# A change to a kernel

A Trainium2 kernel in raw Bass. Each change is traced through the code before it is run; then its result is given, and at the end why.

## The inputs

From the reference program:

~~~python
D_MODEL = 1024
BATCH = 1
SEQ = 256
DEPTH = 1
DEC_BATCH = 8
DEC_SEQ = 1
PAST_LEN = 256
PAGE_SIZE = 128
HEAD_DIM = 64
NSA_HEADS = 8
NSA_KV_HEADS = 2
NSA_GROUP = NSA_HEADS // NSA_KV_HEADS
CMP_BLOCK = 32
CMP_STRIDE = 16
CMP_HIDDEN = 256
SEL_BLOCK = 64
N_SEL = 8
WINDOW = 512
NSA_Q_BLOCK = 64
MOBA_HEADS = 8
MOBA_BLOCK = 256
MOBA_TOPK = 3
MOBA_Q_BLOCK = 32
N_EXPERTS = 32
TOP_K = 4
D_FF = D_MODEL
SWIGLU_LIMIT = 7.0
SWIGLU_ALPHA = 1.702
MOE_BLOCK = 128
ROPE_THETA = 10000.0
EPS = 1e-6
NEG = -1e30
POS_BIG = 1e30
kernel_name = 'nsa_moba_gated_hybrid_moe_step'
~~~

The reference program's inputs, by name, type and shape:

~~~text
x_prompt: float32 [1, 256, 1024]
x_sample: float32 [8, 1, 1024]
cache_nsa_cmp_k: float32 [20, 128, 2, 64]
cache_nsa_cmp_v: float32 [20, 128, 2, 64]
cache_nsa_sel_k: float32 [20, 128, 2, 64]
cache_nsa_sel_v: float32 [20, 128, 2, 64]
cache_nsa_win_k: float32 [8, 256, 2, 64]
cache_nsa_win_v: float32 [8, 256, 2, 64]
cache_moba_k: float32 [20, 128, 8, 64]
cache_moba_v: float32 [20, 128, 8, 64]
page_table: int32 [8, 2]
norm_attn: float32 [1024]
w_in: float32 [1024, 4888]
g_qa: float32 [64]
g_ka: float32 [3, 64]
g_kc: float32 [64]
cmp_pos_k: float32 [32, 64]
cmp_w1_k: float32 [2048, 256]
cmp_w2_k: float32 [256, 64]
cmp_pos_v: float32 [32, 64]
cmp_w1_v: float32 [2048, 256]
cmp_w2_v: float32 [256, 64]
g_qb: float32 [64]
g_kb: float32 [64]
w_up_a: float32 [512, 1024]
w_up_b: float32 [512, 1024]
w_out: float32 [1024, 1024]
norm_ffn: float32 [1024]
w_router: float32 [1024, 32]
b_router: float32 [32]
w_gu: float32 [32, 1024, 2048]
b_gu: float32 [32, 2048]
w_down: float32 [32, 1024, 1024]
b_down: float32 [32, 1024]
~~~

## The kernel

This version passes the check below. Parts that the changes do not touch are left out, as marked.

~~~python
from contextlib import ExitStack
import numpy as np
import concourse.bass as bass
from concourse import mybir
F32 = mybir.dt.float32
I32 = mybir.dt.int32
BF16 = mybir.dt.bfloat16
U32 = mybir.dt.uint32
ALU = mybir.AluOpType
ACT = mybir.ActivationFunctionType
X = mybir.AxisListType.X
P = 128
D = 1024
KC = D // P
SEQ = 256
DB = 8
TOK = SEQ + DB
NT = 3
# ... lines 19 to 25 left out
KVA = NSA_G * HD
NC = 15
CST_R = 16
HID = 256
NEXP, TOPK = 32, 4
# ... lines 31 to 45 left out
def constants():
    p = np.arange(P)
    parts = {}
    parts["ident"] = np.eye(P)
    pos = np.zeros((P, NT))
    pos[:, 0], pos[:, 1], pos[:, 2] = p, p + P, SEQ
    half = HD // 2
    inv = (np.float32(10000.0) ** (-np.arange(half, dtype=np.float32) / np.float32(half))).astype(np.float32)
    ang = pos.astype(np.float32)[:, :, None] * inv
    cos, sin = np.cos(ang.astype(np.float32)), np.sin(ang.astype(np.float32))
    parts["cos"] = np.concatenate([cos, cos], -1)
    parts["sin"] = np.concatenate([-sin, sin], -1)
    parts["causal"] = np.concatenate([np.zeros((P, P)), np.where(p[None, :] > p[:, None], BIG, 0.0)], 1)
# ... lines 59 to 71 stand in the diff
    rz = np.zeros((P, 4, P))
    for j in range(4):
        rz[np.arange(NC), j, 32 * j + np.arange(NC)] = 1.0
# ... lines 75 to 77 left out
    passes = np.arange(PASSES)
# ... lines 79 to 81 left out
    parts["twice_place"] = np.broadcast_to((np.arange(NEXP) == TWICE)[None, :], (P, NEXP))
# ... lines 83 to 93 left out
    at, cols = {}, 0
    for name, a in parts.items():
        n = int(np.prod(a.shape[1:]))
        at[name] = (cols, a.shape[1:])
        cols += n
    packed = np.concatenate([np.asarray(a, np.float32).reshape(P, -1) for a in parts.values()], 1)
    return at, np.ascontiguousarray(packed, dtype=np.float32)
def build(nc, t, const_at, const_w):
    ctx = ExitStack()
    with ctx:
        total = 57040
        arena = ctx.enter_context(nc.sbuf_tensor("arena", [P, total], F32))
        banks = ctx.enter_context(nc.psum_tensor("banks", [P, 8, 512], F32))
# ... lines 107 to 109 left out
        def settle(ins):
            ins.then_inc(dve_chain, 1)
            chained[0] += 1
            nc.vector.wait_ge(dve_chain, chained[0])
        taken = [0]
        def at(offset, *dims):
            n = int(np.prod(dims))
            assert offset + n <= total, (offset, n)
            v = arena[:, offset:offset + n]
            if len(dims) == 1:
                return v
            names = "abcd"[:len(dims)]
            return v.rearrange(f"p ({' '.join(names)}) -> p {' '.join(names)}",
                               **{k: d for k, d in zip(names[1:], dims[1:])})
# ... lines 124 to 135 left out
        blk_at = region(2 * 1536 + 1536)
        v_sel, v_win = take(NT, KVA), take(NT, KVA)
        v_moba = take(NT, 512)
        g_nsa = take(NT, 24)
        qaT, qbT, kbT = take(4, TOK), take(4, TOK), take(4, TOK)
        ksT, kwT = take(TOK), take(TOK)
        kcT = take(NC + 120)
# ... lines 143 to 149 left out
        def const(name):
            c, shape = const_at[name]
            v = cst[:, c:c + int(np.prod(shape))]
            if len(shape) == 2:
                v = v.rearrange("p (a b) -> p a b", b=shape[1])
            return v
        ident, cos, sin = const("ident"), const("cos"), const("sin")
# ... lines 157 to 167 left out
        PAIR = 1536
# ... lines 169 to 178 left out
        def load_item(eng, n):
            s, item = n % RING, items[n]
            if item == "up_a":
                for g in range(NSA_G):
                    dst = ring[64 * g:64 * g + 64, s, :].rearrange("p (c n) -> p c n", c=4)
                    eng.dma_start(dst, up_a[g]).then_inc(ring_in[s], 16)
            elif isinstance(item, tuple):
                _, names, pair = item
                for x in range(2):
                    b, dst = 2 * pair + x, ring[:, s, PAIR * x:PAIR * x + PAIR]
                    for g in range(N_PAGES):
                        page = eng.value_load(pages[0:1, 2 * b + g:2 * b + g + 1], min_val=0, max_val=t["cache_moba_k"].shape[0] - 1)
                        eng.dma_start(dst[:, P * g:P * g + P], t[names[0]][page].rearrange("p h d -> p (h d)")).then_inc(ring_in[s], 16)
                        eng.dma_start(dst[:, 512 + 512 * g:1024 + 512 * g], t[names[2]][page].rearrange("p h d -> p (h d)")).then_inc(ring_in[s], 16)
                    eng.dma_start(dst[:, 256:512].rearrange("p (t n) -> p t n", t=2),
                                  t[names[1]][b].rearrange("(t p) h d -> p t (h d)", p=P)).then_inc(ring_in[s], 16)
            else:
                dst, src = item(s)
                eng.dma_start(dst, src).then_inc(ring_in[s], 16)
# ... lines 198 to 212 left out
        def store(eng, dst, src, group):
            if group not in stored:
                stored[group], store_count[group] = sem(f"stored_{group}"), 0
            eng.dma_start(dst, src).then_inc(stored[group], 16)
# ... lines 217 to 234 left out
        def tiles(row, w=512):
# ... lines 236 to 238 left out
        K_CMP, K_WIN, Q_A, Q_B, K_B, V_B = range(6)
# ... lines 240 to 257 left out
        hidden = [at(d_at + 3240 + 540 * i, 2, NSA_G, 9 * NC) for i in range(2)]
# ... lines 259 to 262 left out
        q_own = at(d_at + 5384, 4, 32)
        own_done, own_summed = sem("own_done"), sem("own_summed")
        cmp_jobs = [(0, q) for q in range(1, 9)] + [(1, q) for q in range(1, 4)] + [(0, 0)] + [(1, q) for q in range(4, 9)] + [(1, 0)]
# ... lines 266 to 278 stand in the diff
        q_stored, q_in, m_scored = sem("q_stored"), [sem(f"q_in{i}") for i in range(2)], sem("m_scored")
        key_products, moba_cols = at(out_at + 448, 2, 512), at(out_at + 1728, 8, 32)
        def query_rows(n, x):
# ... lines 282 to 284 left out
        q_spread, k_turned, k_out, qk_done = sem("q_spread"), sem("k_turned"), [sem("k_out_act"), sem("k_out_dve")], sem("qk_done")
        gate_e, gate_done, gate_rows, d_min, d_exp = (sem("d_" + x) for x in ("ge", "gd", "gr", "min", "exp"))
        d_prob, d_turned, d_kept, pv_done, o_out, o_turned, o_kept = (sem("d_" + x) for x in ("prob", "turned", "kept", "pv", "oout", "oturned", "okept"))
# ... lines 288 to 369 left out
        def load_run(eng, piece, e, k, slot):
            runs = slot_runs(slot)
            first = sum(r.shape[1] for r in runs[:k])
            eng.dma_start(runs[k], rows_of(piece, e)[:, first:first + runs[k].shape[1]]).then_inc(landing(slot)[0], 16)
        def load_piece(eng, piece, e, slot=None):
# ... lines 375 to 379 left out
        def load_last(eng, piece, e):
            for done_by, (part, first, end) in zip(last_in, LAST_RUNS):
                if part == piece[2]:
                    eng.dma_start(weights(piece_slot[piece], first, end - first), rows_of(piece, e)[:, first:end]).then_inc(done_by, 16)
# ... lines 384 to 393 left out
        S_NSA, S_MOBA, S_CMP = 4, 5, 6
# ... lines 395 to 454 left out
        def compress_pool(pool):
# ... lines 456 to 458 left out
            pool.wait_ge(p_turned, 11)
            pool.wait_ge(v_copied, 3)
# ... lines 461 to 467 stand in the diff
            pool.wait_ge(c_final, 2)
            nc.gpsimd.memset(cmp_p, 0.0).then_inc(cmp_exp, 1)
# ... lines 470 to 475 left out
            for step, less in enumerate(("less_first", "less_second", None)):
# ... lines 477 to 493 left out
                    copy(pairs, banks[:, job % 4, 0:2 * P].rearrange("p (a c r) -> p a c r", a=NSA_G, r=8)).then_inc(c_out[e], 1)
        def copy_keys(eng, copy, jobs):
# ... lines 496 to 502 stand in the diff
            pe.wait_ge(cache_in, 16 * 64)
            pe.wait_ge(tile_out, 22)
            for job in range(20):
                if job >= 4:
                    pe.wait_ge(c_out[job % 2], job // 2 - 1)
                if job < 2:
                    mm = nc.tensor.transpose(banks[:, job % 4, 0:CST_R], pos_rows[job][0:CST_R, :], ident[0:CST_R, 0:CST_R])
# ... lines 510 to 518 left out
            for i in range(2):
# ... lines 520 to 523 left out
                for m in range(2):
                    for r in range(CST_R):
                        first = CST_R * (r % 8) + r // 8
                        mm = nc.tensor.matmul(banks[:, 4 + 2 * i + m, 0:19 * NC].rearrange("p (s c) -> p s c", c=NC), w1[:, r, P * m:P * m + P],
                                              rT[i][:, :, first:first + NC], start=(r == 0), stop=(r == CST_R - 1))
                    mm.then_inc(hid_done, 1)
                    if (i, m) == (1, 0):
                        turn_keys(pe, 0)
        def turn_keys(pe, b):
            n = KEYS + b // 2
            rows = cached_rows(n, b % 2)
            if b % 2 == 0:
                pe.wait_ge(ring_in[n % RING], landed[n])
            if b >= 4:
                pe.wait_ge(k_out[b % 2], b // 2 - 1)
# ... lines 539 to 549 stand in the diff
            for g in range(N_PAGES):
                mm = nc.tensor.transpose(banks[:, S_MOBA, P * g:P * g + P], moba_cols[:, 4 * g:4 * g + 4, :].rearrange("p j q -> p (j q)"), ident)
# ... lines 552 to 560 stand in the diff
            pe.wait_ge(h_ready, 4 * (i + 1))
            for part, rows, s0 in pieces:
                n = rows // NC
                for g in range(NSA_G):
                    for m in range(2):
                        mm = nc.tensor.matmul(banks[0:rows, 6 + i, P * part + HD * g:P * part + HD * g + HD],
                                              hidden[i][:, m, g, NC * s0:NC * (s0 + n)], w2[i][:, m, :], start=(m == 0), stop=(m == 1))
            mm.then_inc(packed_done, 1)
        def gate_tile(pe, f):
# ... lines 570 to 574 left out
            for c in range(KC):
                mm = nc.tensor.matmul(banks[:, B_GATE, 0:TOK], w[:, c, P * (f % 4):P * (f % 4) + P], xnT[:, c, :], start=(c == 0), stop=(c == KC - 1))
            mm.then_inc(g_done, 1)
        def attend_pe(pe):
# ... lines 579 to 612 stand in the diff
                pe.wait_ge(k_out[e], 4)
            for i in range(2):
                for j in range(4):
                    c = 60 * i + NC * j
                    for g in range(2):
                        half = slice(64 * g, 64 * g + 64)
                        mm = nc.tensor.matmul(banks[:, 2 + g, c:c + NC], qaT[half, j, P * i:P * i + P], kcT[half, 0:NC], start=True, stop=True)
# ... lines 620 to 644 left out
            def unit_values(u):
# ... lines 646 to 654 left out
                if kind == "moba":
                    for i, _, n, _ in blocks_of(units[u]):
                        for k in range(n // P):
                            for x in range(2):
                                mm = nc.tensor.matmul(bank[x][:, P * i:P * i + P], v_moba[:, k, P * j + 64 * x:P * j + 64 * x + 64],
                                                      probT[u % 2][x][:, P * tile:P * tile + P], start=(k == 0), stop=(k == n // P - 1),
                                                      tile_position=(0, 64 * x))
                            tile += 1
                else:
                    for v in (v_sel, v_win):
                        for k in range(i + 1):
                            for x in range(2):
                                nc.tensor.matmul(bank[x][:, P * i:P * i + P], v[:, k, 64 * x:64 * x + 64], probT[u % 2][x][:, P * tile:P * tile + P],
                                                 start=(tile == 0), stop=False, tile_position=(0, 64 * x))
                            tile += 1
                    for x in range(2):
                        mm = nc.tensor.matmul(bank[x][:, P * i:P * i + P], vcZ[:, j, 64 * x:64 * x + 64], cmp_pT[:, 2 * x + i, :],
                                              start=False, stop=True, tile_position=(0, 64 * x))
                mm.then_inc(a_pv, 1)
            def turn_cached_probs():
                pe.wait_ge(a_min, 4 * UNITS)
                for i, (src, new) in enumerate(((p_nsa, own_new[:, 0, :]), (p_moba, own_new[:, 1, :]))):
                    pe.wait_ge(d_prob, i + 1)
                    for k in range(2):
# ... lines 679 to 685 stand in the diff
            pe.wait_ge(cmp_ready, 1)
            for n in range(4):
                mm = nc.tensor.transpose(banks[:, B_PV, P * n:P * n + P], cmp_p[:, n // 2, n % 2, :], ident)
# ... lines 689 to 698 left out
            pe.wait_ge(d_kept, 7)
            for e in range(2):
                pe.wait_ge(a_kept[e], UNITS)
            for half in range(2):
# ... lines 703 to 707 left out
                for term in range(3):
                    for b in batches:
                        row, w = 32 * (b % 4), 8 * b
                        lhsT, rhs = ((pT_mnew[0:DB, w:w + 32], v_moba[0:DB, 2, :]) if term == 0 else
                                     (pT_moba[:, term - 1, w:w + 32], rows[b][:, 512 * term:512 * term + 512]))
                        nc.tensor.matmul(banks[row:row + 32, 4 + half, :], lhsT, rhs, start=(term == 0), stop=(term == 2), tile_position=(0, row))
                if half == 0:
# ... lines 715 to 728 stand in the diff
            pe.wait_ge(o_out, 3)
            for n in range(2):
                nc.tensor.transpose(banks[:, 0, P * n:P * n + P], o_nsa[:, n, :], ident)
            for n in range(2):
                for j in range(4):
                    mm = nc.tensor.transpose(banks[:, 1 + n, P * j:P * j + P], o_moba[:, n, P * j:P * j + P], ident)
# ... lines 735 to 750 left out
        def compress_act(act):
# ... lines 752 to 754 left out
            for k in range(4):
                if k == 2:
                    copy_keys(act, nc.scalar.copy, (0,))
# ... lines 758 to 763 left out
            n = sum(b[2] for b in blocks_of(units[u]))
            copy(probT[u % 2][x][:, 0:n], banks[:, B_T + x, 0:n]).then_inc(a_kept[x], 1)
        def attend_act(act):
            copy_keys(act, nc.scalar.copy, (2,))
            act.wait_ge(c_ms, 1)
            nc.scalar.activation(kc_ss, kc_ss, ACT.Sqrt).then_inc(c_root, 1)
            copy_keys(act, nc.scalar.copy, (4,))
# ... lines 771 to 777 stand in the diff
            flat = cmp_s.rearrange("p a b c -> p (a b c)")
            nc.scalar.activation(flat, flat, ACT.Exp, scale=-1.0).then_inc(cmp_exp, 1)
            def gate(f):
                act.wait_ge(g_done, f + 1)
                nc.scalar.activation(sig[:, f, :], banks[:, B_GATE, 0:TOK], ACT.Tanh, scale=0.5).then_inc(g_sig, 1)
            for u in range(UNITS + 1):
                done = 0
                if u < UNITS:
                    for x in range(2):
                        for k, (i, _, n, c) in enumerate(blocks_of(units[u])):
# ... lines 788 to 793 left out
                else:
                    keep(act, nc.scalar.copy, 0, u - 1)
                    act.wait_ge(d_turned, 2)
                    for k in range(2):
                        src = banks[:, 1, P * k:P * k + P].rearrange("p (j q) -> p j q", q=32)[:, :, 0:16].rearrange("p j (b h) -> p j b h", h=2)
                        dst = pT_moba[:, k, 0:64].rearrange("p (b j h) -> p j b h", b=8, j=4)
                        nc.scalar.copy(dst, src).then_inc(d_kept, 1)
# ... lines 801 to 807 stand in the diff
            for n in range(2):
                act.wait_ge(pv_done, n + 1)
                nc.scalar.copy(o_moba[:, n, :], banks[:, 4 + n, :]).then_inc(o_out, 1)
            gate(14)
            act.wait_ge(o_turned, 1)
            for j in range(4):
                for x in range(2):
                    half = slice(64 * x, 64 * x + 64)
                    src = banks[half, 1:3, P * j + 2 * j + x:P * j + 2 * j + x + 97:32]
                    last = nc.scalar.copy(obT[half, j, SEQ:TOK].rearrange("p (n b) -> p n b", n=2), src)
            last.then_inc(o_kept, 1)
            gate(15)
        def compress_dve(dve):
            copy_rows(dve, nc.vector.tensor_copy, 1)
            def spread_queries():
                dve.wait_ge(q_spread, 3)
                dve.wait_ge(p_copied, 11)
# ... lines 825 to 832 stand in the diff
                flat = sig_nsa.rearrange("p a b -> p (a b)")
                settle(nc.vector.tensor_scalar(flat, flat, 1.0, None, ALU.add))
                nc.vector.reciprocal(flat, flat).then_inc(gate_done, 1)
# ... lines 836 to 850 left out
            for k in range(4):
# ... lines 852 to 864 left out
                for g in range(NSA_G):
                    nc.vector.scalar_tensor_tensor(hidden[k // 2][:, k % 2, g, :].rearrange("p (s c) -> p s c", c=NC), view(bend[k], g), 1.0,
                                                   view(pre[k], g), ALU.add, ALU.mult).then_inc(h_ready, 1)
        def attend_dve(dve):
            copy_keys(dve, nc.vector.tensor_copy, (1,))
            dve.wait_ge(n_clear, CLEARED + 3)
            for i, dst in enumerate((kc_rows, vc_rows)):
                dve.wait_ge(packed_done, i + 1)
                for part, rows, _ in pieces:
                    nc.vector.tensor_scalar(dst[0:rows, part, :], banks[0:rows, 6 + i, P * part:P * part + P], 0.5, None, ALU.mult).then_inc(rows_out, 1)
            dve.wait_ge(rows_out, 4)
            x = kc_rows.rearrange("p a (g d) -> p (a g) d", d=HD)
            sq = kc_sq.rearrange("p (a d) -> p a d", d=HD)
            settle(nc.vector.tensor_tensor(sq, x, x, ALU.mult))
# ... lines 879 to 886 stand in the diff
            settle(nc.vector.reciprocal(kc_ss, kc_ss))
            settle(nc.vector.tensor_tensor(x, x, kc_ss.unsqueeze(2).broadcast_to([P, 4, HD]), ALU.mult))
            nc.vector.tensor_tensor(x, x, head_gain[:, 6, :].unsqueeze(1).broadcast_to([P, 4, HD]), ALU.mult).then_inc(c_normed, 1)
# ... lines 890 to 903 stand in the diff
                    for i in range(2):
                        nc.vector.tensor_tensor(cmp_s[:, g, i, :].rearrange("p (j c) -> p j c", c=NC), banks[:, 2 + g, 60 * i:60 * i + 60].rearrange("p (j c) -> p j c", c=NC),
                                                const("cmp_out")[:, i, :].unsqueeze(1).broadcast_to([P, 4, NC]), ALU.add).then_inc(cmp_read, 1)
                dve.wait_ge(cmp_read, 4)
                s = cmp_s.rearrange("p a b (j c) -> p (a b) j c", c=NC)
                settle(nc.vector.tensor_reduce(cmp_min, s, X, ALU.min))
                nc.vector.tensor_tensor(s, s, cmp_min.unsqueeze(3).broadcast_to([P, 4, 4, NC]), ALU.subtract).then_inc(cmp_exp, 1)
            def compressed_rest():
                s = cmp_s.rearrange("p a b (j c) -> p (a b) j c", c=NC)
# ... lines 913 to 930 left out
            def unit_min(u):
# ... lines 932 to 934 left out
                for x in range(2):
                    for k, (i, _, n, c) in enumerate(blocks_of(units[u])):
                        nc.vector.tensor_tensor_reduce(prob[u % 2][x][:, c:c + n], banks[:, 2 * (u % 2) + x, c:c + n], causal[:, 2 * P - n:2 * P],
                                                       1.0, 3e38, ALU.add, ALU.min, mins[u % 2][:, 2 * x + k:2 * x + k + 1]).then_inc(a_min, 1)
            def unit_scale(u):
# ... lines 940 to 946 left out
                for x in range(2):
                    for k, (i, _, n, c) in enumerate(blocks_of(units[u])):
                        p = prob[u % 2][x][:, c:c + n]
                        nc.vector.tensor_scalar(p, p, sums[u % 2][:, 2 * x + k:2 * x + k + 1], None, ALU.mult).then_inc(a_scaled, 1)
            def unit_out(u):
                kind, j, i = units[u]
                if closes(units[u]):
                    dve.wait_ge(a_pv, u + 1)
                    nc.vector.tensor_copy((obT if kind == "moba" else oaT)[:, j, 0:SEQ], banks[:, B_PV, 0:SEQ]).then_inc(a_out, 1)
            compressed()
# ... lines 957 to 963 stand in the diff
                if i != 1:
                    settle(nc.vector.tensor_tensor(weight, weight, soft[0:rows, 8 + i:9 + i], ALU.mult))
                scaled = nc.vector.tensor_scalar(p[0:rows, :], p[0:rows, :], weight, None, ALU.mult)
                if i < 2:
                    settle(scaled)
                    scaled = nc.vector.tensor_scalar(own_new[:, i, :], const(("own_nsa", "own_moba")[i]), p[:, 256:257], None, ALU.mult)
# ... lines 970 to 980 left out
            dve.wait_ge(d_turned, 1)
            for k in range(2):
                nc.vector.tensor_copy(pT_nsa[:, k, 0:P], banks[:, 0, P * k:P * k + P]).then_inc(d_kept, 1)
            nc.vector.tensor_copy(pT_new[0:8, 0:P], banks[0:8, 0, 256:384]).then_inc(d_kept, 1)
            unit_out(UNITS - 1)
            dve.wait_ge(pv_done, 2)
            nc.vector.tensor_copy(o_nsa.rearrange("p a b -> p (a b)"), banks[:, B_PV, 0:256]).then_inc(o_out, 1)
            dve.wait_ge(o_turned, 1)
            for g in range(2):
                half = slice(64 * g, 64 * g + 64)
                src = banks[half, 0, 0:256].rearrange("p (b x) -> p b x", x=32)[:, :, 4 * g:4 * g + 4]
                nc.vector.tensor_copy(oaT[half, :, SEQ:TOK].rearrange("p j b -> p b j"), src).then_inc(o_kept, 1)
        def merge_dve(dve):
            dve.wait_ge(g_sig, 16)
            for m in range(KC):
                for x in range(2):
                    dve.wait_ge(up_done, 2 * m + x + 1)
                    s = sig[:, 8 * x + m, :]
                    nc.vector.scalar_tensor_tensor(s, s, 1.0, banks[:, 4 + 2 * (m % 2) + x, 0:TOK], ALU.add, ALU.mult).then_inc(up_scaled, 1)
# ... lines 1000 to 1023 left out
        hits = old_prob.take(TOPK, NEXP)
# ... lines 1025 to 1056 left out
        BG, BU, BX, BT, BA, BY, BS = 0, 1, 2, 3, 4, 5, 6
# ... lines 1058 to 1087 left out
        def turn_rows(pe, q):
            pe.wait_ge(S["xkept"], q + 1)
            for k in range(4):
                first = 2 * P * (k // 2) + k % 2
                mm = nc.tensor.transpose(banks[:, BT, P * k:P * k + P], xg[:, first:first + 2 * P - 1:2], ident)
            mm.then_inc(S["xturned"], 1)
        def scatter_banks(c):
            first = (BS, BX, BA, BS)[c]
# ... lines 1096 to 1116 left out
        def gate_up(pe, q, parts, half, scattered=None, between=None, biased=False):
# ... lines 1118 to 1185 left out
        def down(pe, q, parts, half, picks=pick, product=aT, bank=BY, between=None):
# ... lines 1187 to 1236 left out
        def gain_rowsT(dve, q, rows=xgT):
# ... lines 1238 to 1259 left out
        def keep_out(act, q, half, scattered, items=None, bank=BY, both=False):
# ... lines 1261 to 1269 left out
        def select(position):
            for i in range(2):
                nc.vector.tensor_scalar(sel[:, i, :], const("iota")[:, 0:CAP], position(i), h_inv[:, i:i + 1], ALU.is_equal, ALU.mult)
            nc.vector.tensor_scalar(sel_tail[0:TAIL, :], const("iota")[0:TAIL, 0:CAP], position(2)[0:TAIL], None, ALU.is_equal).then_inc(S["sel"], 1)
        def picked(one_hot, half):
            nc.vector.tensor_copy(pick[0:SPLIT, 64 * half:64 * half + 64], one_hot.broadcast_to([SPLIT, 64])).then_inc(S["pick"], 1)
        def clip_product(dve, q, first=BG):
            dve.wait_ge(S["gu"], q + 1)
            nc.vector.tensor_scalar(gate, banks[:, first, :], LIMIT, None, ALU.min).then_inc(S["clip"], 1)
            nc.vector.tensor_scalar(up, banks[:, first + 1, :], LIMIT, -LIMIT, ALU.min, ALU.max).then_inc(S["clip"], 1)
# ... lines 1280 to 1299 left out
        def select_by_slot(dve, pair, slot_number, items=None):
# ... lines 1301 to 1305 left out
            nc.vector.tensor_scalar(selT, banks[:, BT, 0:TOK], slot_number, None, ALU.is_equal).then_inc(S["stkept"], 1)
            dve.wait_ge(S["stkept"], 2 * pair + 1)
            nc.vector.tensor_tensor(selT, banks[:, BA, 0:TOK], selT, ALU.mult).then_inc(S["stkept"], 1)
        def add(dve, pair):
            for c in range(4):
                dve.wait_ge(S["scat"], 4 * pair + c + 1)
                v = acc[:, c:c + 5:4, :]
                nc.vector.tensor_tensor(v, scatter_banks(c)[:, :, 0:TOK], v, ALU.add).then_inc(S["added"], 1)
# ... lines 1314 to 1321 left out
        def store_tokens(sp, before):
            y_prompt, y_sample = t["y_prompt"], t["y_sample"].rearrange("a b d -> (a b) d")
            for count, (i, n, bank) in enumerate(LAST_SUMS):
                cols = slice(512 * n, 512 * n + 512)
                sp.wait_ge(t_added, before + count + 1)
                dst = y_sample[:, cols] if i == 2 else y_prompt[0, P * i:P * i + P, cols]
                sp.dma_start(dst, sums_to[i][sum_rows(i, n), cols]).then_inc(stored["y"], 16)
# ... lines 1329 to 1400 left out
        def route_act(act):
# ... lines 1402 to 1405 left out
            def square(k, i, cols, done):
                r = ROWS[i]
                act.wait_ge(h_done, done)
                nc.scalar.activation(unused_sq[0:r, 0:cols.stop - cols.start], h[0:r, i, cols], ACT.Square, accum_out=h_ss[0:r, k:k + 1]).then_inc(r_sq, 1)
# ... lines 1410 to 1436 left out
        def route_dve(dve):
# ... lines 1438 to 1450 left out
            def choose(i, bank, k):
# ... lines 1452 to 1459 left out
                nc.vector.tensor_reduce(chosen[0:r, i, :], hits[0:r].rearrange("p k e -> p e k"), X, ALU.add).then_inc(r_chosen, 1)
# ... lines 1461 to 1485 left out
            def pick_rows(i):
                r = ROWS[i]
                nc.vector.tensor_scalar(sel_rows[0:r, i, :], const("iota")[0:r, 0:CAP], rank[0:r, i, 0:1], h_inv[0:r, i:i + 1], ALU.is_equal, ALU.mult).then_inc(rows_picked, 1)
# ... lines 1489 to 1525 left out
        def experts_pe(pe):
# ... lines 1527 to 1538 left out
            def lists(c):
                if c == 1:
                    pe.wait_ge(l_wanted, 1)
                    nc.tensor.matmul(banks[:, 7, 0:1], const("before"), over[:, 1:2], start=True, stop=True).then_inc(l_found, 1)
                if c == 3:
                    pe.wait_ge(l_wanted, 2)
                    nc.tensor.matmul(banks[:, 7, 1:2], const("before"), over[:, 3:4], start=True, stop=True)
                    nc.tensor.matmul(banks[:, 7, 2:3], const("over_expert"), over[:, 2:3], start=True, stop=True)
                    nc.tensor.matmul(banks[:, 7, 3:5], ones, over[:, 2:4], start=True, stop=True).then_inc(l_found, 1)
            def tables(c):
                if c == 1:
# ... lines 1550 to 1557 left out
                    nc.tensor.matmul(banks[:, 7, 32:48], const("over_base"), over_hot, start=True, stop=True).then_inc(l_found, 1)
# ... lines 1559 to 1723 left out
        def experts_dve(dve):
            ranks = lambda q: (lambda i: rank_of[:, i, bass.ds(q, 1)])
            expert = lambda q: expert_at[0:SPLIT, bass.ds(q, 1)]
            def lists():
                dve.wait_ge(l_found, 2)
                settle(nc.vector.tensor_copy(lst[:, 0:4], banks[:, 7, 1:5]))
                nc.vector.tensor_scalar(over_hot, const("iota")[:, 0:16], lst[:, 0:1], over[:, 3:4], ALU.is_equal, ALU.mult).then_inc(l_wanted, 1)
# ... lines 1731 to 1856 left out
            def add_turned(i):
                r = ROWS[i]
                for half in range(2):
                    dve.wait_ge(f_turned, 6 if i == 2 else 2 * i + half + 1)
                    cols = slice(512 * half, 512 * half + 512)
                    nc.vector.tensor_tensor(sums_to[i][sum_rows(i, half), cols], banks[0:r, (BS, BX, BS)[i] + half, :], h[0:r, i, cols], ALU.add).then_inc(f_added, 1)
# ... lines 1863 to 1896 left out
        with nc.Block() as block:
            @block.sync
            def _(sp):
                first, source = items[0](0)
                sp.dma_start(x[:, 0, :], t["x_prompt"][0, 0:P, :]).then_inc(x_in[0], 16)
                sp.dma_start(cst[:, 0:P], t["const"][:, 0:P]).then_inc(ident_in, 16)
                sp.dma_start(gain_rows, t["norm_attn"].rearrange("(c p) -> c p", p=P)).then_inc(gain_in, 16)
                sp.dma_start(first[:, 0:KC // 2, :], source[:, 0:KC // 2, :]).then_inc(half_in, 16)
                sp.dma_start(x[:, 1, :], t["x_prompt"][0, P:2 * P, :]).then_inc(x_in[1], 16)
                sp.dma_start(x[0:DB, 2, :], t["x_sample"].rearrange("a b d -> (a b) d")).then_inc(x_in[2], 16)
                sp.dma_start(first[:, KC // 2:KC, :], source[:, KC // 2:KC, :]).then_inc(ring_in[0], 16)
# ... lines 1908 to 1910 left out
                sp.dma_start(cst[:, P:const_w], t["const"][:, P:const_w]).then_inc(const_in, 16)
# ... lines 1912 to 1916 left out
                def keep_kv(n):
                    sp.wait_ge(rope_done, n + 1)
                    for name, c, j in stores[n]:
                        p_out, s_out = t["p_" + name], t["s_" + name]
                        store(sp, p_out.rearrange("a (t p) h d -> p (a t) (h d)", p=P), tiles(raw[n])[:, :, c:c + KVA], n)
                        dst = s_out.rearrange("a b h d -> (a b) (h d)") if n == K_CMP else s_out[:, SEQ, :, :].rearrange("a h d -> a (h d)")
# ... lines 1923 to 1954 left out
            def _(pe):
# ... lines 1956 to 1961 left out
                nc.tensor.transpose(banks[:, 7, 256:256 + KC], gain_rows, ident[0:KC, 0:KC]).then_inc(n_turned, 1)
# ... lines 1963 to 2012 left out
                def turn(n):
                    pe.wait_ge(rope_done, n + 1)
                    row = raw[n % 4]
# ... lines 2016 to 2043 left out
            def _(act):
# ... lines 2045 to 2060 left out
                def evacuate(n, between=None):
# ... lines 2062 to 2068 left out
                    for i in range(2):
                        act.wait_ge(proj_done, 3 * n + i + 1)
                        src = banks[:, 2 * (n % 2) + i, 0:w]
                        if n == V_B:
                            nc.scalar.copy(v_moba[:, i, :], src).then_inc(tile_out, 1)
                            continue
                        nc.scalar.copy(tiles(raw[n % 4], w)[:, i, :], src).then_inc(tile_out, 1)
                        nc.scalar.activation(tiles(squares[n % 2], w)[:, i, :], src, ACT.Square).then_inc(tile_out, 1)
# ... lines 2077 to 2086 left out
                    if n == K_CMP:
                        nc.scalar.copy(v_sel[0:DB, 2, :], bank[96:96 + DB, 0:P]).then_inc(dec_out, 1)
                    if n == K_WIN:
                        nc.scalar.copy(v_win[0:DB, 2, :], bank[32:32 + DB, 0:P]).then_inc(dec_out, 1)
# ... lines 2091 to 2097 left out
                def copies(n):
                    for k in range(jobs_of[n]):
# ... lines 2100 to 2102 left out
                        if n in (K_CMP, K_WIN):
                            dst, j = (ksT, 2) if n == K_CMP else (kwT, 0)
                            nc.scalar.copy(dst[:, 0:SEQ], bank[:, 0:SEQ])
                            nc.scalar.copy(dst[:, SEQ:TOK], bank[:, 256 + 32 * j:256 + 32 * j + DB]).then_inc(p_copied, 1)
                        elif k < 2:
                            nc.scalar.copy(turned_to[n][:, 2 * k:2 * k + 2, 0:SEQ], bank.rearrange("p (j c) -> p j c", j=2)).then_inc(p_copied, 1)
                        else:
                            nc.scalar.copy(turned_to[n][:, :, SEQ:TOK], bank[:, 0:P].rearrange("p (j b) -> p j b", j=4)[:, :, 0:DB]).then_inc(p_copied, 1)
# ... lines 2111 to 2125 left out
            def _(pool):
# ... lines 2127 to 2134 left out
                nc.gpsimd.tensor_copy(v_sel[:, 0:2, :], tiles(raw[K_CMP])[:, :, 384:512]).then_inc(v_copied, 1)
                pool.wait_ge(tile_out, 8)
                nc.gpsimd.tensor_copy(v_win[:, 0:2, :], tiles(raw[K_WIN])[:, :, 128:256]).then_inc(v_copied, 1)
# ... lines 2138 to 2140 left out
            def _(dve):
# ... lines 2142 to 2172 left out
                for n in range(5):
                    row, ss = raw[n % 4], head_ss[n % 2]
# ... lines 2175 to 2231 left out
def kernel(**inputs):
    import concourse.bacc as _bacc
    from concourse.bass_utils import run_bass_kernel_spmd as _run
    const_at, packed = constants()
# ... lines 2236 to 2246 left out
~~~

## The check

Each version is built for the chip and then run in the instruction-level simulator with its race detector on. The run must end, and the outputs must be finite and agree with the reference within bounds. A version can fail by a data race, a semaphore race, a deadlock, NaN or inf, wrong values, a read of memory that it has not written, or a refusal by the build. The simulator fills memory that was never written with NaN and refuses most reads of bytes that still belong to an earlier tile.

## Change 1, to the kernel above

~~~diff
--- before.py
+++ after.py
@@ -59,13 +59,13 @@
     valid = (np.arange(NC) * 16 + 31)[None, None, :] <= pos[:, :2, None]
     parts["cmp_out"] = np.where(valid, 0.0, BIG)
     parts["cmp_in"] = np.where(valid, 1.0, 0.0)
-    r = p % 64
-    b, h, br = r // 8, r % 8, p // 64
+    h, br, b = p % 8, p // 16 % 2, 4 * (p // 8 % 2) + p // 32
     parts["dec_cmp"] = np.where((np.arange(120) // NC)[None, :] == b[:, None], 0.0, BIG)
     hc = np.arange(24)
     parts["gate_sel"] = (hc // 3 == h[:, None]) & (hc % 3 == 1 + br[:, None])
     parts["gate_cmp"] = (hc // 3 == h[:, None]) & (hc % 3 == 0)
     parts["own_nsa"] = np.arange(8)[None, :] == b[:, None]
+    parts["own_pick"] = np.arange(16)[None, :] == (8 * br + b)[:, None]
     q = p % 32
     parts["own_moba"] = (np.arange(8)[None, :] == (q // 2)[:, None]) & (q < 16)[:, None]
     parts["req_rows"] = p[:, None] == b[None, :]
@@ -266,13 +266,15 @@
         pieces = [(0, NC, 0), (1, 120, 9 - 8)]
         GELU_C = float(np.sqrt(2.0 / np.pi))
         oaT, obT = at(out_at, 4, TOK), at(out_at + 4 * TOK, 4, TOK)
-        q_nsa, q_cmp, q_moba = at(blk_at, 576), at(blk_at + 576, 64), at(blk_at + 640, 4, 272)
+        STRIP = 56
+        q_nsa, q_cmp, q_moba = at(blk_at, DB * STRIP), at(blk_at + DB * STRIP, P), at(blk_at + 640, 4, 272)
         p_nsa, p_moba, p_cmp = at(blk_at + 1728, 257), at(blk_at + 1988, 257), at(blk_at + 2248, 120)
         pT_nsa, pT_new, pT_moba = at(blk_at + 2368, 2, 152), at(blk_at + 2672, 152), at(blk_at + 2824, 2, 88)
-        pT_mnew, pT_cmp = at(blk_at + 3000, 88), at(blk_at + 3088, 88)
-        own_new = at(blk_at + 3176, 2, 8)
-        soft = at(blk_at + 3192, 24)
-        o_nsa, o_moba = at(blk_at + 3216, 2, P), at(blk_at + 3472, 2, 512)
+        pT_mnew, pT_cmp = at(blk_at + 3000, 88), at(blk_at + 3088, 152)
+        own_new, own_hits = at(blk_at + 3240, 2, 8), at(blk_at + 3256, 16)
+        soft = at(blk_at + 3272, 24)
+        o_nsa, o_moba = at(blk_at + 3296, 2, P), at(blk_at + 3552, 2, 512)
+        assert 3552 + 1024 <= 3 * 1536
         sig_nsa = g_nsa
         kT = [at(k_at + 512 * i, 512) for i in range(4)]
         q_rows = nc.dram_tensor("q_rows", (DB, 512), F32, kind="Internal").ap()
@@ -461,7 +463,7 @@
             for n in (K_CMP, K_WIN, K_B):
                 pool.wait_ge(stored[n], store_count[n])
             nc.gpsimd.memset(at(blk_at, 640), 0.0).then_inc(q_spread, 1)
-            nc.gpsimd.memset(at(blk_at + 2368, 808), 0.0).then_inc(q_spread, 1)
+            nc.gpsimd.memset(at(blk_at + 2368, 872), 0.0).then_inc(q_spread, 1)
             nc.gpsimd.memset(q_own, 0.0).then_inc(q_spread, 1)
             pool.wait_ge(c_turned, 20)
             nc.gpsimd.memset(kc_rows, 0.0).then_inc(n_clear, 1)
@@ -496,7 +498,7 @@
             for b in jobs:
                 eng.wait_ge(k_turned, b + 1)
                 if b >= 4:
-                    eng.wait_ge(qk_done, b - 3)
+                    eng.wait_ge(qk_done, 1)
                 copy(kT[b % 4], banks[:, b % 4, :]).then_inc(k_out[b % 2], 1)
         def compress_pe(pe):
             pe.wait_ge(small_in, 64)
@@ -539,11 +541,16 @@
             for i in range(4):
                 mm = nc.tensor.transpose(banks[:, b % 4, P * i:P * i + P], rows[:, P * i:P * i + P], ident)
             mm.then_inc(k_turned, 1)
-        def cached_scores(pe, b):
-            pe.wait_ge(k_out[b % 2], b // 2 + 1)
+        def row_of(b):
+            return 32 * (b % 4) + 8 * (b // 4)
+        def cached_scores(pe, u):
+            for e in range(2):
+                pe.wait_ge(k_out[e], 2 * u + 2)
             for br in range(2):
-                mm = nc.tensor.matmul(banks[64 * br:64 * br + 64, S_NSA, 0:256], q_nsa[:, 64 * b:64 * b + 64], kT[b % 4][:, 256 * br:256 * br + 256],
-                                      start=(b == 0), stop=(b == DB - 1), skip_group_check=True)
+                for t in range(4):
+                    first = STRIP * (4 * u + t) + 24 - 16 * br - 8 * u
+                    mm = nc.tensor.matmul(banks[32 * t:32 * t + 32, S_NSA, 0:256], q_nsa[:, first:first + 32], kT[t][:, 256 * br:256 * br + 256],
+                                          start=(u == 0 and br == 0), stop=(u == 1 and br == 1), skip_group_check=True, tile_position=(0, 32 * t))
             mm.then_inc(qk_done, 1)
         def turn_moba_scores(pe):
             pe.wait_ge(m_scored, DB)
@@ -552,9 +559,9 @@
             mm.then_inc(qk_done, 1)
         def own_scores(pe):
             for br in range(2):
-                nc.tensor.matmul(banks[64 * br:64 * br + 64, 7, 256:256 + DB], q_cmp, (ksT, kwT)[br][:, SEQ:TOK], start=True, stop=True)
+                nc.tensor.matmul(banks[:, 7, 256 + DB * br:256 + DB * br + DB], q_cmp, (ksT, kwT)[br][:, SEQ:TOK], start=True, stop=True)
             for j in range(4):
-                mm = nc.tensor.matmul(banks[32 * j:32 * j + 32, 7, 264:264 + DB], q_own[:, j, :], kbT[:, j, SEQ:TOK], start=True, stop=True, tile_position=(0, 32 * j))
+                mm = nc.tensor.matmul(banks[32 * j:32 * j + 32, 7, 272:272 + DB], q_own[:, j, :], kbT[:, j, SEQ:TOK], start=True, stop=True, tile_position=(0, 32 * j))
             mm.then_inc(own_done, 1)
         def packed(pe, i):
             pe.wait_ge(bent, i + 3)
@@ -579,34 +586,31 @@
             packed(pe, 0)
             turn_keys(pe, 1)
             turn_keys(pe, 2)
+            turn_keys(pe, 3)
             pe.wait_ge(const_in, 16)
             pe.wait_ge(q_spread, 4)
+            packed(pe, 1)
+            turn_keys(pe, 4)
             cached_scores(pe, 0)
-            packed(pe, 1)
-            turn_keys(pe, 3)
             pe.wait_ge(rows_out, 4)
             own_scores(pe)
             for j in range(4):
                 mm = nc.tensor.matmul(banks[:, 6, P * j:P * j + P], const("spread")[0:NC, j, :], vc_rows[0:NC, 0, :], start=True, stop=True)
             mm.then_inc(c_final, 1)
-            cached_scores(pe, 1)
-            turn_keys(pe, 4)
+            turn_keys(pe, 5)
+            turn_keys(pe, 6)
             pe.wait_ge(own_summed, 2)
             for i in range(2):
                 nc.tensor.matmul(banks[:, S_NSA + i, 256:257], ident, soft[:, 16 + i:17 + i], start=(i == 1), stop=True, skip_group_check=True)
-            cached_scores(pe, 2)
-            turn_keys(pe, 5)
+            turn_keys(pe, 7)
             pe.wait_ge(c_normed, 1)
             for part, rows, _ in pieces:
                 mm = nc.tensor.transpose(banks[:, 7, NC * part:NC * part + rows], kc_rows[0:rows, part, :], ident[0:rows, 0:rows])
             mm.then_inc(c_final, 1)
-            for b in range(3, DB):
-                cached_scores(pe, b)
-                if b + 3 < DB:
-                    turn_keys(pe, b + 3)
             turn_moba_scores(pe)
+            cached_scores(pe, 1)
             pe.wait_ge(c_kept, 2)
-            nc.tensor.matmul(banks[0:64, S_CMP, 0:120], q_cmp, kcT[:, NC:NC + 120], start=True, stop=True)
+            nc.tensor.matmul(banks[:, S_CMP, 0:120], q_cmp, kcT[:, NC:NC + 120], start=True, stop=True)
             pe.wait_ge(gate_done, 1)
             nc.tensor.matmul(banks[:, S_CMP, 128:152], const("req_rows")[0:DB, :], sig_nsa[0:DB, 2, :], start=True, stop=True).then_inc(gate_rows, 1)
             for e in range(2):
@@ -679,7 +683,7 @@
                         nc.tensor.transpose(banks[:, i, P * k:P * k + P], src[:, P * k:P * k + P], ident)
                     nc.tensor.transpose(banks[0:8, i, 256:384], new, ident).then_inc(d_turned, 1)
                 pe.wait_ge(d_prob, 3)
-                nc.tensor.transpose(banks[0:120, 2, 0:64], p_cmp[0:64, :], ident[0:64, 0:64]).then_inc(d_turned, 1)
+                nc.tensor.transpose(banks[0:120, 2, 0:P], p_cmp, ident).then_inc(d_turned, 1)
             unit_scores(0)
             gate_tile(pe, 0)
             gate_tile(pe, 1)
@@ -715,14 +719,14 @@
                     pe.wait_ge(a_out, 8)
                 for term in range(7):
                     for b in batches:
-                        row, w = 32 * (b % 4), 8 * b
+                        row, w = 32 * (b % 4), row_of(b)
                         br, k = divmod(term, 3)
                         if term == 6:
                             lhsT, rhs = pT_cmp[0:120, w:w + 32], vc_rows[0:120, 1, :]
                         elif k == 0:
-                            lhsT, rhs = pT_new[0:DB, 64 * br + w:64 * br + w + 32], (v_sel, v_win)[br][0:DB, 2, :]
+                            lhsT, rhs = pT_new[0:DB, 16 * br + w:16 * br + w + 32], (v_sel, v_win)[br][0:DB, 2, :]
                         else:
-                            lhsT, rhs = pT_nsa[:, k - 1, 64 * br + w:64 * br + w + 32], rows[b][:, 256 * br + P * (k - 1):256 * br + P * k]
+                            lhsT, rhs = pT_nsa[:, k - 1, 16 * br + w:16 * br + w + 32], rows[b][:, 256 * br + P * (k - 1):256 * br + P * k]
                         mm = nc.tensor.matmul(banks[row:row + 32, B_PV, P * half:P * half + P], lhsT, rhs, start=(term == 0), stop=(term == 6), tile_position=(0, row))
                 mm.then_inc(pv_done, 1)
             gate_tile(pe, 14)
@@ -771,7 +775,7 @@
             act.wait_ge(c_final, 2)
             nc.scalar.copy(kcT, banks[:, 7, 0:NC + 120]).then_inc(c_kept, 1)
             copy_keys(act, nc.scalar.copy, (6,))
-            for i, (dst, src, rows) in enumerate(((p_nsa, banks[:, S_NSA, 0:257], P), (p_moba, banks[:, S_MOBA, 0:257], P), (p_cmp[0:64, :], p_cmp[0:64, :], 64))):
+            for i, (dst, src, rows) in enumerate(((p_nsa, banks[:, S_NSA, 0:257], P), (p_moba, banks[:, S_MOBA, 0:257], P), (p_cmp, p_cmp, P))):
                 act.wait_ge(d_min, i + 1)
                 nc.scalar.activation(dst, src, ACT.Exp, scale=-1.0, bias=soft[0:rows, i:i + 1], accum_out=soft[0:rows, 4 + i:5 + i]).then_inc(d_exp, 1)
             act.wait_ge(cmp_exp, 2)
@@ -801,7 +805,7 @@
                     src = banks[0:8, 1, 256:384].rearrange("p (j q) -> p j q", q=32)[:, :, 0:16].rearrange("p j (b h) -> p j b h", h=2)
                     nc.scalar.copy(pT_mnew[0:8, 0:64].rearrange("p (b j h) -> p j b h", b=8, j=4), src).then_inc(d_kept, 1)
                     act.wait_ge(d_turned, 3)
-                    nc.scalar.copy(pT_cmp[0:120, 0:64], banks[0:120, 2, 0:64]).then_inc(d_kept, 1)
+                    nc.scalar.copy(pT_cmp[0:120, 0:P], banks[0:120, 2, 0:P]).then_inc(d_kept, 1)
                 if u == 0:
                     gate(0)
                 gate(u + 1)
@@ -825,8 +829,12 @@
                 for g in range(2):
                     half = slice(64 * g, 64 * g + 64)
                     src = qaT[half, :, SEQ:TOK].rearrange("p j b -> p b j")
-                    nc.vector.tensor_copy(q_nsa[half, :].rearrange("p (b x) -> p b x", x=72)[:, :, 4 * g:4 * g + 4], src)
-                    nc.vector.tensor_copy(q_cmp[half, :].rearrange("p (b x) -> p b x", x=8)[:, :, 4 * g:4 * g + 4], src)
+                    nc.vector.tensor_copy(q_nsa[half, :].rearrange("p (b x) -> p b x", x=STRIP)[:, :, 24 + 4 * g:28 + 4 * g], src)
+                    for br in range(2):
+                        for u in range(2):
+                            by_row = q_cmp[half, :].rearrange("p (t x) -> p t x", x=32)
+                            first = 16 * br + 8 * u + 4 * g
+                            nc.vector.tensor_copy(by_row[:, :, first:first + 4], src[:, 4 * u:4 * u + 4, :])
                     last = nc.vector.tensor_copy(q_own[half, :, 0:16].rearrange("p j (b x) -> p j b x", x=2)[:, :, :, g], qbT[half, :, SEQ:TOK])
                 last.then_inc(q_spread, 1)
                 dve.wait_ge(gate_e, 1)
@@ -879,8 +887,9 @@
             settle(nc.vector.tensor_reduce(kc_ss, sq, X, ALU.add))
             nc.vector.tensor_scalar(kc_ss, kc_ss, 1.0 / HD, EPS, ALU.mult, ALU.add).then_inc(c_ms, 1)
             dve.wait_ge(own_done, 1)
-            for i in range(2):
-                nc.vector.tensor_tensor_reduce(own_new[:, i, :], banks[:, 7, 256 + DB * i:256 + DB * i + DB], const(("own_nsa", "own_moba")[i]), 1.0, 0.0,
+            for i, (hits, mask) in enumerate(((own_hits, "own_pick"), (own_new[:, 1, :], "own_moba"))):
+                first, n = 256 + 16 * i, 16 - 8 * i
+                nc.vector.tensor_tensor_reduce(hits, banks[:, 7, first:first + n], const(mask), 1.0, 0.0,
                                                ALU.mult, ALU.add, soft[:, 16 + i:17 + i]).then_inc(own_summed, 1)
             copy_keys(dve, nc.vector.tensor_copy, (3,))
             dve.wait_ge(c_root, 1)
@@ -890,14 +899,14 @@
             dve.wait_ge(c_final, 1)
             nc.vector.tensor_copy(vcZ.rearrange("p a b -> p (a b)"), banks[:, 6, :]).then_inc(c_kept, 1)
             copy_keys(dve, nc.vector.tensor_copy, (5, 7))
-            dve.wait_ge(qk_done, DB + 1)
+            dve.wait_ge(qk_done, 3)
             for i in range(2):
                 nc.vector.tensor_reduce(soft[:, i:i + 1], banks[:, S_NSA + i, 0:257], X, ALU.min).then_inc(d_min, 1)
             dve.wait_ge(gate_rows, 1)
-            nc.vector.tensor_tensor_reduce(p_cmp[0:64, :], banks[0:64, S_CMP, 0:120], const("dec_cmp")[0:64, :], 1.0, 3e38,
-                                           ALU.add, ALU.min, soft[0:64, 2:3]).then_inc(d_min, 1)
+            nc.vector.tensor_tensor_reduce(p_cmp, banks[:, S_CMP, 0:120], const("dec_cmp"), 1.0, 3e38,
+                                           ALU.add, ALU.min, soft[:, 2:3]).then_inc(d_min, 1)
             nc.vector.tensor_tensor_reduce(o_nsa[:, 0, 0:24], banks[:, S_CMP, 128:152], const("gate_sel"), 1.0, 0.0, ALU.mult, ALU.add, soft[:, 8:9])
-            settle(nc.vector.tensor_tensor_reduce(o_nsa[0:64, 1, 0:24], banks[0:64, S_CMP, 128:152], const("gate_cmp")[0:64, :], 1.0, 0.0, ALU.mult, ALU.add, soft[0:64, 10:11]))
+            settle(nc.vector.tensor_tensor_reduce(o_nsa[:, 1, 0:24], banks[:, S_CMP, 128:152], const("gate_cmp"), 1.0, 0.0, ALU.mult, ALU.add, soft[:, 10:11]))
             def compressed():
                 dve.wait_ge(cmp_sem, 1)
                 for g in range(2):
@@ -957,7 +966,7 @@
             unit_min(0)
             compressed_rest()
             unit_scale(0)
-            for i, (p, rows, cols) in enumerate(((p_nsa, P, 257), (p_moba, P, 257), (p_cmp, 64, 120))):
+            for i, (p, rows, cols) in enumerate(((p_nsa, P, 257), (p_moba, P, 257), (p_cmp, P, 120))):
                 dve.wait_ge(d_exp, i + 1)
                 weight = soft[0:rows, 4 + i:5 + i]
                 settle(nc.vector.reciprocal(weight, weight))
~~~

### Trace

1. Hunks in the diff's order.
 - Constants: rows are renumbered with `h, br, b = p % 8, p // 16 % 2, 4 * (p // 8 % 2) + p // 32`; `own_pick` is new, 16 columns.
 - Layout at `blk_at`: `q_nsa` becomes 8 strips of 56, `q_cmp` 128 columns, `pT_cmp` 152, `own_hits` is new, later offsets move.
 - Pool memset: 808 becomes 872 columns.
 - `copy_keys`: for `b >= 4` the wait becomes `qk_done` at 1.
 - `cached_scores(pe, u)`: two calls, each over four batches, into bank 4, waiting on both `k_out`.
 - `own_scores`: bank 7, columns 256:272 and 272:280.
 - `attend_pe`: new order of `turn_keys`, `packed`, `cached_scores` and `own_scores`.
 - `p_cmp` transpose, value products, Exp, `pT_cmp` copy: 128 rows, and `row_of(b)`.
 - DVE: query spread, own sums, `qk_done` at 3, reduces, weights.

2. Row numbering. `row_of(b)` is `32 * (b % 4) + 8 * (b // 4)`. For p = 0, b = 0, br = 0. For p = 56 (32 + 16 + 8), b = 4 + 1 = 5, br = 1, h = 0, and row_of(5) + 16 is 40 + 16 = 56. For p = 127, b = 7, br = 1, h = 7, and row_of(7) + 16 + 7 = 104 + 23 = 127. The constants and the products agree.

3. Query strips. Does the 32-column slice stay in its strip? `first = STRIP * (4 * u + t) + 24 - 16 * br - 8 * u`. With u = 0, t = 0, br = 0 it is 24:56, with data at 24..31 landing in rows 0..7. With u = 0, t = 2, br = 1 it is 120:152, with strip 112..167 and data at 136, row offset 16. With u = 1, t = 3, br = 1 it is 392:424; the strip is 392..447 and the data starts at 416, row offset 24. Unused columns are zeros from the 640-column memset. `q_cmp` ends at 448 + 128 = 576, also inside that memset. This closes.

4. Layout. `pT_cmp` at 3088 + 152 = 3240, where `own_new` starts. 2368 + 872 = 3240, so the memset ends exactly there. 3240 + 16 = 3256, 3256 + 16 = 3272, 3272 + 24 = 3296, 3296 + 256 = 3552, and 3552 + 1024 = 4576 <= 4608. No overlap is visible. The constant grows by 16 columns; the total of the arena cannot be formed from the printed lines.

5. Bank 4 accumulation. Does the start in `cached_scores(0)` cover each quadrant? `start=(u == 0 and br == 0)` runs once per t, on 32 rows each. The PSUM page of the Trainium skill states that such a start clears the bits of the whole bank in the quadrants written. Each quadrant thus gets one clearing, the later three products add, and the `soft` matmul at column 256 with `start=(i == 1)` finds its bit clear for i = 0 and overwrites. The products also pass through different column tiles, at `tile_position=(0, 32 * t)`. This holds.

6. Own scores. Bank 7 columns 256:264 and 264:272 hold br = 0 and 1, 272:280 the MoBA part. The DVE reads `first, n = 256 + 16 * i, 16 - 8 * i`, that is 256:272 and 272:280. `own_pick` selects column 8 * br + b. The shapes agree.

7. Key turns. `turn_keys(4)` waits `k_out[0]` at 1, `turn_keys(5)` waits `k_out[1]` at 1, 6 and 7 wait for 2. Each is the copy that emptied the same bank, so the banks are covered. `turn_keys(4)` precedes `cached_scores(0)`, which is harmless since it fills bank 0 and `kT[0]` is only overwritten after `qk_done` at 1.

8. Who supplies the waits of `cached_scores(0)`? The call waits `k_out[e]` at `2 * u + 2`, so 2 for both engines. Copies go to `k_out[b % 2]`, each `+1`.
 - `k_out[0]`: key 0 in `compress_act` with `copy_keys(act, nc.scalar.copy, (0,))` and key 2 first in `attend_act`. Both come from `turn_keys(0)` and `turn_keys(2)`, already issued. The value reaches 2.
 - `k_out[1]`: key 1 at the top of `attend_dve`, and key 3 in `copy_keys(dve, nc.vector.tensor_copy, (3,))`.
 The second increment therefore depends on where the DVE stands.

9. DVE order up to key 3. After key 1 it waits `n_clear`, `packed_done` 1 and 2, `rows_out` 4, then squares and reduces, increments `c_ms`, and then meets `dve.wait_ge(own_done, 1)`. Only after that and the two `own_summed` reduces does `copy_keys(..., (3,))` stand. `packed_done` at 2 is given, since `packed(pe, 1)` now precedes `cached_scores(pe, 0)`. So the DVE comes as far as `own_done`.

10. Who raises `own_done`? Among the printed lines only `mm.then_inc(own_done, 1)` in `own_scores`. In the new `attend_pe` the order is `turn_keys(pe, 4)`, `cached_scores(pe, 0)`, `pe.wait_ge(rows_out, 4)`, `own_scores(pe)`. Does anything let the PE issue `own_scores` past the wait? The architecture page of the Trainium skill says each engine has its own instruction stream and program counter, so a later matmul cannot be reached while the PE's own wait stands in front.

11. The cycle by values. PE: `k_out[0]` = 2, `k_out[1]` = 1, needs 2. DVE: `own_done` = 0, needs 1, and behind it lies the copy of key 3. That copy is the only printed source of the second `k_out[1]` increment; keys 5 and 7 come later still and also wait `qk_done` at 1, which `cached_scores(0)` supplies. In the version before, `cached_scores(0)` needed only `k_out[0]` at 1 and the next call `k_out[1]` at 1, so key 3 was not needed ahead of `own_scores`. The wait is now widened to both engines without key 3 moving on the DVE. No schedule breaks this.

12. Remaining places, briefly. ACT: key 2, `c_ms` and the Sqrt proceed, then `copy_keys` for key 4 waits `qk_done` at 1, also behind the stuck PE. `qk_done` at 3 would be `cached_scores(0)`, `turn_moba_scores` and `cached_scores(1)`, a consistent count. `pT_nsa` slices reach at most 16 + 104 + 32 = 152, the buffer's width.

13. Weighing. Layout, row numbering and accumulation agree. The circular wait between PE (`k_out[1]` at 2) and DVE (`own_done` at 1) is certain on every schedule and lies before any result is produced. A build refusal through the wider constant remains a small possibility. The forecast is a deadlock in `cached_scores(pe, 0)`.

Verdict before the run: it deadlocks (chance of passing: 2 in 100).

### Result

The version deadlocked.

~~~text
DeadlockException: Deadlock detected!
simulate(): machine quiescent with 59 timeline(s) still parked — deadlock:
  core 0 I-3358: parked on SemWait { wait: SyncWait { sync_type: semaphore, id: 165, ant_name: Some("k_out_dve"), wait_mode: sem_ge_imm, wait_value: Some(2), wait_reg: None }, receive_overhead_ns: 29 }
  core 0 I-617: parked on SemWait { wait: SyncWait { sync_type: semaphore, id: 163, ant_name: Some("k_turned"), wait_mode: sem_ge_imm, wait_value: Some(6), wait_reg: None }, receive_overhead_ns: 0 }
[cut]
~~~

## Trying a fix

Step 11 found it. I-3358, parked on `k_out_dve` at 2, is the PE's wait in `cached_scores(pe, 0)`; the missing increment is key 3's copy, behind `own_done`. The wait of I-617 for `k_turned` at 6 needs `turn_keys(pe, 5)`, behind that same PE wait. The message is cut.

~~~diff
--- before.py
+++ after.py
@@ -887,4 +887,5 @@
             settle(nc.vector.tensor_reduce(kc_ss, sq, X, ALU.add))
             nc.vector.tensor_scalar(kc_ss, kc_ss, 1.0 / HD, EPS, ALU.mult, ALU.add).then_inc(c_ms, 1)
+            copy_keys(dve, nc.vector.tensor_copy, (3,))
             dve.wait_ge(own_done, 1)
             for i, (hits, mask) in enumerate(((own_hits, "own_pick"), (own_new[:, 1, :], "own_moba"))):
@@ -892,5 +893,4 @@
                 nc.vector.tensor_tensor_reduce(hits, banks[:, 7, first:first + n], const(mask), 1.0, 0.0,
                                                ALU.mult, ALU.add, soft[:, 16 + i:17 + i]).then_inc(own_summed, 1)
-            copy_keys(dve, nc.vector.tensor_copy, (3,))
             dve.wait_ge(c_root, 1)
             settle(nc.vector.reciprocal(kc_ss, kc_ss))
~~~

Key 3 needs only `k_turned` at 4, which `turn_keys(pe, 3)` supplies before `cached_scores(pe, 0)`. Its copy then raises `k_out_dve` to 2, and the PE can reach `own_scores`. The DVE's key order and counts stay the same. The risk left is memory shared with `kT[3]` in left-out lines, now written earlier, or a numerical or ring fault that the deadlock hid; both look less likely than a pass. Chance of passing: 83 in 100.

The patched version passed the check.

The pass confirms the move: key 3's copy no longer waits for `own_done`. It does not show the patch clean on a chip, where the patched version was not run. The patch cures the fault and keeps all of the change. The copy still follows the `kc_rows` squares and reduces, so `cached_scores(pe, 0)` waits for them too, though its scores do not need them. The printed lines show no other place to mend.

## Why change 1 failed

The rule comes from the code: a wait cannot be met while every increment that could still meet it stands behind a wait on work that the waiter issues later.

Before the change, `cached_scores(pe, b)` waited on one engine's counter. Key 3's increment was first needed by `cached_scores(pe, 3)`, well after `own_scores` had been issued.

A chip would hang too (not run): the Trainium skill's architecture page gives each engine its own instruction stream, synchronized only through semaphores.

The trace in hindsight. The forecast was right, and steps 8 to 11 decided it; their counts hold on recount.

Step 13 is false in "before any result is produced". Pool waits for `stored[n]` at `store_count[n]` before the memsets that raise `q_spread`, and the PE waits for `q_spread` at 4 first, so the `t["p_" + name]` stores made in `keep_kv` for those groups have already landed.

Step 4's unformed arena total and step 13's "small possibility" of a build refusal are settled: the version was built and simulated. Step 10 rested on printed lines only, and said so; the parked wait fits it. The layout, strip and accumulation steps were not tested by the failing run, which stopped earlier; the patched version keeps those lines and passed.

To carry over. When a wait is moved, raised or merged with others, as the per-batch waits were here, find for each counter the increment that reaches the awaited value, and check that no wait ahead of it depends on work the waiting engine issues later.
